# A change to a kernel

A Trainium2 kernel in raw Bass. Each change is traced through the code before it is run; then its result is given, and at the end why.

## The inputs

From the reference program:

~~~python
D_MODEL = 1024
BATCH = 1
SEQ = 256
DEPTH = 2
DEC_BATCH = 8
DEC_SEQ = 8
PAST_LEN = 1024
PAGE_SIZE = 128
HEAD_DIM = 64
ATTN_W = D_MODEL // 2
N_Q_HEADS = ATTN_W // HEAD_DIM
N_KV_HEADS = N_Q_HEADS // 4
Q_GROUP = N_Q_HEADS // N_KV_HEADS
KV_W = N_KV_HEADS * HEAD_DIM
WINDOW = 128
BLOCK = 128
ROT_DIM = HEAD_DIM // 4
ROPE_THETA = 500000.0
SSM_W = D_MODEL - ATTN_W
SSM_GROUP_CH = 16
N_SSM_GROUPS = SSM_W // SSM_GROUP_CH
SSM_STATE = 64
DT_MIN = 1e-3
DT_MAX = 1e-1
MIX_W = ATTN_W + SSM_W
IN_W = ATTN_W + 2 * KV_W + ATTN_W + 2 * SSM_W
SPLIT_IDX = (ATTN_W, ATTN_W + KV_W, ATTN_W + 2 * KV_W, 2 * ATTN_W + 2 * KV_W,
             2 * ATTN_W + 2 * KV_W + SSM_W)
EPS = 1e-6
NEG_INF = -1e30
kernel_name = "hymba_swa_sink_s5_adaln_step"
~~~

The reference program's inputs, by name, type and shape:

~~~text
x_prompt: float32 [1, 256, 1024]
x_sample: float32 [8, 8, 1024]
cache_k: float32 [2, 8, 128, 2, 64]
cache_v: float32 [2, 8, 128, 2, 64]
state_ssm_re: float32 [2, 8, 32, 64]
state_ssm_im: float32 [2, 8, 32, 64]
c_prompt: float32 [1, 1024]
c_sample: float32 [8, 1024]
norm_g: float32 [2, 1024]
w_ada: float32 [2, 1024, 3072]
b_ada: float32 [2, 3072]
w_in: float32 [2, 1024, 2304]
attn_sinks: float32 [2, 8]
ssm_a_re: float32 [2, 32, 64]
ssm_a_im: float32 [2, 32, 64]
ssm_log_dt: float32 [2, 32]
ssm_b_re: float32 [2, 32, 64, 16]
ssm_b_im: float32 [2, 32, 64, 16]
ssm_c_re: float32 [2, 32, 16, 64]
ssm_c_im: float32 [2, 32, 16, 64]
ssm_d: float32 [2, 32, 16]
w_glu: float32 [2, 512, 512]
b_glu: float32 [2, 512]
w_out: float32 [2, 1024, 1024]
final_g: float32 [1024]
~~~

## The kernel

This version passes the check below. Parts that the changes do not touch are left out, as marked.

~~~python
from contextlib import ExitStack
import numpy as np
import concourse.bass as bass
from concourse import mybir
from concourse.alu_op_type import AluOpType as ALU
F32 = mybir.dt.float32
F32R = mybir.dt.float32r
ACT = mybir.ActivationFunctionType
AX = mybir.AxisListType
P = 128
D = 1024
KT = D // P
DEPTH = 2
SEQ = 256
NB = 8
T = 8
NS = NB * T
TOK = SEQ + NS
J = TOK // T
JP = SEQ // T
PAD = 16
NPAIR = 2 * J + PAD
HD = 64
NQ = 4
KV = 2
WIN = 128
COL_K, COL_V, COL_ZA, COL_U, COL_ZS = 512, 640, 768, 1280, 1792
NI = 16
GC = 16
NST = 64
G = 2 * NI
MT = 4
# ... lines 33 to 35 left out
CT = 1 + NB
# ... lines 37 to 53 left out
AROW = 32
# ... lines 55 to 58 left out
QUADS = ((("q1", 1, 0), ("za0", 1, 1), ("za2", 0, 4), ("zs0", 1, 2), ("zs3", 0, 5), ("out3", 1, 3)),
         (("za2", 1, 4), ("zs3", 1, 5)))
QUAD_LOADS = ({"q1": 0, "za2": 1, "zs0": 2, "zs3": 3, "glu1": 4, "out5": 5}, {"za0": 0, "glu1": 1})
# ... lines 62 to 68 stand in the diff
def chunk_units(x):
    return [f"ss{4 * x + n}" if x < 4 else f"gate{4 * x - 16 + n}" for n in range(4)]
# ... lines 71 to 80 left out
LAST_PROJ_JOBS = ["yT4", "yT5"]
LAST_JOBS = ["yT0", "yT1", "yT2", "rmsF", "yT3"]
# ... lines 83 to 89 stand in the diff
def work_jobs():
# ... lines 91 to 101 stand in the diff
        jobs += [(l, x) for x in (("kcT0", "kcT1", "rope3", "rope4", "vT", "K0") if l == 0 else
                                  ("kcT0", "kcT1", "K0", "rope3", "rope4", "vT"))]
        if ahead:
            jobs.append((l + 1, "at1"))
        jobs += [(l, x) for x in ("ktok", "sc00", "sc01", *[f"y{n}" for n in range(4)],
                                  "sc10", "sc11", "sc12", "sc13", "ss0", "ss1", "at4", "state")]
        if ahead:
            jobs.append((l + 1, "at2"))
        jobs += [(l, x) for x in ("PT0", "PT1", "PT2", "PT3", "at5", "PT4", "PT5", "PTc", "PTn", "pv0", "pv1", "pvs")]
        if ahead:
            jobs.append((l + 1, "at3"))
    return jobs + [(DEPTH, job) for job in LAST_JOBS]
# ... lines 114 to 141 left out
class Ring:
# ... lines 143 to 149 left out
    def bank(self, l, job):
        return self.banks[self._at(l, job)[0]]
# ... lines 152 to 154 left out
    def ready(self, l, job):
        b, k = self._at(l, job)
        return self._filled[b], k + 1
    def taken(self, l, job):
        b, k = self._at(l, job)
        return self._emptied[b], k + 1
    def filled(self, l, job):
        return self._filled[self._at(l, job)[0]]
    def emptied(self, l, job):
        return self._emptied[self._at(l, job)[0]]
class Steps:
    def __init__(self, eng, sem):
        self.eng, self.sem, self.n = eng, sem, 0
    def add(self, ins):
        self.n += 1
        ins.then_inc(self.sem, 1)
    def wait(self):
        self.eng.wait_ge(self.sem, self.n)
# ... lines 173 to 197 left out
def build(nc, a, out):
    ctx = ExitStack()
    with ctx:
        def sb(name, shape, dt=F32):
            return ctx.enter_context(nc.sbuf_tensor(name, shape, dt))
        def sem(name):
            return ctx.enter_context(nc.semaphore(name))
# ... lines 205 to 238 left out
        WB = R2[:, :].rearrange("p (n r i q) -> p n r i q", n=4, r=2, i=4)
# ... lines 240 to 244 left out
        h0 = R3[:, 1024:1024 + 2 * P].rearrange("p (r q) -> p r q", r=2)
# ... lines 246 to 268 left out
        stage = hn[:, :, :].rearrange("p a b -> p (a b)")[:, 0:4 * P].rearrange("p (n q) -> p n q", n=4)
        ga = sb("ga", [P, MT, TOK])
        gs = sb("gs", [P, MT, TOK])
# ... lines 272 to 278 left out
        epsb = sb("epsb", [P, 1])
        warm = sb("warm", [P, 1])
        sm = sb("sm", [P, 3, 5, 8])
# ... lines 282 to 334 left out
        kv_stored, state_stored, cache_copied, y_stored = (sem(n) for n in
                                                            ("kv_stored", "state_stored", "cache_copied", "y_stored"))
# ... lines 337 to 339 left out
        work = Ring(banks[3:8], [sem(f"work_filled{b}") for b in range(5)],
                    [sem(f"work_emptied{b}") for b in range(5)], work_jobs())
        def normed_at(l, k):
            return (norm_done, l * (KT - 1) + k + 1) if k < KT - 1 else work.taken(l, "rb")
# ... lines 344 to 349 stand in the diff
        ssm_exp = sem("ssm_exp")
        ssm_val = sem("ssm_val")
# ... lines 352 to 363 left out
        max_ready, p_exp, p_ready = sem("max_ready"), sem("p_exp"), sem("p_ready")
# ... lines 365 to 371 left out
        def _(sp):
# ... lines 373 to 375 left out
            def load(l, unit):
# ... lines 377 to 384 left out
                elif kind in ("q", "za"):
                    for kv in reversed(range(KV)):
                        c0 = (0 if kind == "q" else COL_ZA) + kv * NQ * HD + m * HD
                        src = a["w_in"][l, :, c0:c0 + HD].rearrange("(k p) c -> p k c", p=P)
# ... lines 389 to 393 left out
                elif kind == "glu":
                    src = a["w_glu"][l, :, m * 2 * P:(m + 1) * 2 * P].rearrange("(k p) c -> p k c", p=P)
                    sp.dma_start(dst.rearrange("p (k c) -> p k c", k=MT), src).then_inc(landed, 16)
                else:
                    for kv in range(KV):
                        r0 = kv * NQ * HD
                        src = a["w_out"][l, r0:r0 + NQ * HD, m * P:(m + 1) * P].rearrange("(k p) c -> p k c", p=HD)
                        sp.dma_start(tiles[kv * HD:(kv + 1) * HD, 0:MT, :], src).then_inc(landed, 16)
                    src = a["w_out"][l, MT * P:, m * P:(m + 1) * P].rearrange("(k p) c -> p k c", p=P)
                    sp.dma_start(tiles[:, MT:KT, :], src).then_inc(landed, 16)
            def caches(l):
# ... lines 405 to 408 left out
                for r, name in enumerate(("state_ssm_re", "state_ssm_im")):
                    src = a[name][own].rearrange("o b (i h) p -> (o b i) (h p)", h=2)
# ... lines 411 to 415 left out
            def skew(l, s):
                if s == 0:
                    sp.wait_ge(zeros_set, 4)
                    sp.wait_ge(*work.taken(l, "K0"))
# ... lines 420 to 438 left out
            def y_turns(l):
                for n in range(4):
                    sp.wait_ge(*work.taken(l, f"y{n}"))
# ... lines 442 to 444 left out
                sp.wait_ge(y_out, (l + 1) * 128)
                sp.wait_ge(skew_in, (l + 1) * 2 * T * 16)
# ... lines 447 to 452 stand in the diff
                    .then_inc(vcache_in, 16)
            sp.dma_start(crow[0:1, :], a["c_prompt"]).then_inc(cond_in, 16)
# ... lines 455 to 488 left out
            for own, unit in UNITS[14:]:
# ... lines 490 to 498 left out
                if unit in QUAD_LOADS[l]:
                    load_quad(l, QUAD_LOADS[l][unit])
# ... lines 501 to 512 stand in the diff
                return nc.tensor.matmul(out_, lhsT, rhs, start=start, stop=stop, skip_group_check=free)
            pe.wait_ge(const_in, 16)
# ... lines 515 to 535 left out
            def turn_inputs_B():
                pe.wait_ge(b_in, 16 * 2)
                for n in range(2):
                    b = proj.bank(0, f"BT{n}")
                    for c in range(8):
                        src = Braw[:, n * 8 + c:2048:GC]
# ... lines 542 to 572 left out
                    ins = mm(work.bank(l, "rb")[:, tile * P:tile * P + rows],
                             rstd[0:rows, 0, tile:tile + 1].to_broadcast([rows, P]), ident[0:rows, 0:rows], True, True)
                ins.then_inc(work.filled(l, "rb"), 1)
            def modulation(l, unit):
# ... lines 577 to 581 left out
                src = place(l, unit)
# ... lines 583 to 617 left out
            def project_two(l, jobs, tiles, together):
                for job, k in [(job, k) for k in tiles for job in jobs] if together else \
                        [(job, k) for job in jobs for k in tiles]:
                    if k == 0:
                        pe.wait_ge(used_of(l, job), uses_at(l, job))
                        pe.wait_ge(*proj.room(l, job))
                    if together or job == jobs[0]:
                        pe.wait_ge(h_ready, l * KT + k + 1)
                    o, cols = proj.bank(l, job)[:, 0:TOK], slice(k * P, (k + 1) * P)
                    ins = hi_passes(o, job, k, cols, k, k == 0)
                    if k == KT - 1:
                        ins.then_inc(hi_used, 1)
                    ins = lo_pass(o, job, k, cols, k, k == KT - 1)
                    if k == KT - 1:
                        ins.then_inc(proj.filled(l, job), 1)
            def rope(l, n):
# ... lines 634 to 637 left out
                pe.wait_ge(*proj.taken(l, f"q{n}" if n < 4 else "k"))
                mm(work.bank(l, job)[:, 0:TOK], rot, qraw[:, n % 2, :], True, True).then_inc(work.filled(l, job), 1)
            def turn_B(l, n):
                job, r, q = f"WB{n}", n % 2, n // 2
                pe.wait_ge(*work.room(l, job))
                pe.wait_ge(wb_ready, l * 8 + n + 1)
                b = work.bank(l, job)
                for i in range(4):
                    ins = nc.tensor.transpose(b[:, i * P:(i + 1) * P], WB[:, q, r, i, :], ident)
                ins.then_inc(work.filled(l, job), 1)
            def values(l):
                pe.wait_ge(*proj.taken(l, "v"))
# ... lines 650 to 654 left out
            for l in range(DEPTH):
                if l == 0:
                    pe.wait_ge(*work.taken(0, "cT"))
                    for m in range(4):
                        modulation(0, f"ss{m}")
                    sum_squares(0, "rms", 1)
# ... lines 661 to 664 left out
                            turn_modulation(0, 0)
                    turn_inputs_B()
# ... lines 667 to 685 stand in the diff
                    turn_B(l, n)
                for m in range(2, 4):
                    project(l, f"u{m}")
                for n in TURNED_AFTER[l].get("u3", ()):
                    turn_B(l, n)
                for m in range(4):
# ... lines 692 to 695 left out
                    for n in TURNED_AFTER[l].get(f"q{m}", ()):
                        turn_B(l, n)
                    if m == 2:
                        pe.wait_ge(h0_in, l * 32 + 32)
                        pe.wait_ge(*work.room(l, "h0"))
                        for r in range(2):
                            ins = nc.tensor.transpose(work.bank(l, "h0")[:, r * P:(r + 1) * P], h0[:, r, :], ident)
                        ins.then_inc(work.filled(l, "h0"), 1)
# ... lines 704 to 706 left out
                for n in range(8):
                    job, r, q = f"S{n}", n % 2, n // 2
                    pe.wait_ge(*work.room(l, job))
                    pe.wait_ge(*work.taken(l, f"WB{n}"))
# ... lines 711 to 721 left out
                def kernels():
                    pe.wait_ge(g_ready, l + 1)
                    pe.wait_ge(blocks_set, 2)
                    pe.wait_ge(*work.room(l, "K0"))
                    for n in range(4):
                        for r in range(2):
                            for q in range(4):
                                i = 4 * q + n
                                ins = mm(work.bank(l, "K0")[q * 2 * GC:(q + 1) * 2 * GC, n * P:(n + 1) * P],
                                         Bblk[:, r, i].rearrange("p h c -> p (h c)"),
                                         Gm[:, r, i, 0:T].rearrange("p t c -> p (t c)"), r == 0, r == 1, True)
                    ins.then_inc(work.filled(l, "K0"), 1)
                if l:
                    kernels()
                project(l, "k")
                rope(l, 3)
# ... lines 738 to 747 stand in the diff
                pe.wait_ge(*work.room(l, "ktok"))
                pe.wait_ge(*work.taken(l, "rope4"))
# ... lines 750 to 755 left out
                for kv in range(KV):
                    rows = slice(kv * HD, (kv + 1) * HD)
# ... lines 758 to 831 left out
                def turn_probabilities(tiles):
                    for n in tiles:
# ... lines 834 to 836 left out
                        for i in range(NQ):
                            src = P0[:, kv, i, :] if n < 2 else P1[:, kv, i, (n // 2 - 1) * P:(n // 2) * P]
# ... lines 839 to 941 left out
        def _(act):
# ... lines 943 to 957 left out
            def inputs_B():
                for n in range(2):
                    act.wait_ge(*proj.ready(0, f"BT{n}"))
                    src = proj.bank(0, f"BT{n}")[:, :].rearrange("p (c w) -> p w c", c=8)
# ... lines 962 to 968 left out
            def inputs_C():
                for n in range(4):
                    l, r = n // 2, n % 2
                    act.wait_ge(*work.ready(0, f"CT{n}"))
                    for h in range(2):
                        rows = slice(h * NST, (h + 1) * NST)
                        src = work.bank(0, f"CT{n}")[rows, :].rearrange("p (i h c) -> p i h c", h=2, c=GC)[:, :, h, :]
# ... lines 976 to 980 left out
                step.wait()
# ... lines 982 to 987 left out
            fn(zz[:, 3, :], rowsT[:, P + 2 * W:P + 3 * W], ACT.Exp).then_inc(ssm_val, 1)
            act.wait_ge(ssm_exp, 2)
            fn(zz[:, 6, :], zz[:, 4, :], ACT.Exp).then_inc(ssm_val, 1)
            def hi_part(l, n):
                unit = DENSE[n]
                act.wait_ge(loaded_of(l, unit), loads_at(l, unit))
                if n >= HL or l:
                    act.wait_ge(hi_used, l * len(DENSE) + n - HL + 1)
                fn(w_hi[:, n % HL, :], place(l, unit), ACT.Copy).then_inc(hi_done, 1)
            def root(l, job):
                act.wait_ge(*work.ready(l, job))
                fn(rstd[:, 0, 0:3], work.bank(l, job)[:, 0:3], ACT.Sqrt, bias=epsb[:, 0:1]).then_inc(rstd_raw, 1)
            act.wait_ge(mean_set, 3)
            def modulation_rows(l, x):
                unit = f"ss{4 * x + 3}" if x < 4 else f"gate{4 * x - 13}"
                act.wait_ge(used_of(l, unit), uses_at(l, unit))
                n = AM_JOBS.index((l, f"am{x}"))
                if n:
                    before, job = AM_JOBS[n - 1]
                    act.wait_ge(*work.ready(before, f"at{job[2:]}"))
                fn(arow_of(l, x), ada.bank(l, f"am{x}")[:, :], ACT.Copy).then_inc(ada.emptied(l, f"am{x}"), 1)
            def fetch_table():
                step.add(fn(warm[:, 0:1], epsb[:, 0:1], ACT.Sqrt))
# ... lines 1011 to 1016 stand in the diff
                    ssm_sines()
                    modulation_rows(0, 1)
# ... lines 1019 to 1036 stand in the diff
                        if k >= 2:
                            act.wait_ge(h_ready, l * KT + k - 1)
                        fn(hf[:, k % 2, 0:SEQ], xn(k)[:, 0:SEQ], ACT.Identity,
                           scale=mod[:, KT + k, 0:1], bias=mod[:, k, 0:1]).then_inc(hp_done, 1)
                    for k in (pair, pair + 1):
                        act.wait_ge(hs_done, l * KT + k + 1)
                        act.wait_ge(hp_done, l * KT + k + 1)
                        fn(h_hi[:, k, :], hf[:, k % 2, :], ACT.Copy).then_inc(hhi_done, 1)
                for m in range(4):
                    act.wait_ge(*proj.ready(l, f"u{m}"))
                    fn(u_sb[:, m], proj.bank(l, f"u{m}")[:, 0:TOK].rearrange("p (j t) -> p t j", t=T), ACT.Copy)\
                        .then_inc(proj.emptied(l, f"u{m}"), 1)
                    hi_part(l, m + 2)
                    act.wait_ge(*proj.taken(l, f"u{m}"))
                    act.dma_start(u_dram[m * 8:(m + 1) * 8].rearrange("g c t j -> (g c) (t j)"),
                                  u_sb[:, m].rearrange("p t j -> p (t j)")).then_inc(u_out, 16)
                    if (l, m) == (0, 1):
# ... lines 1054 to 1056 left out
                        for h in range(2):
                            rows = slice(h * NST, (h + 1) * NST)
                            fn(Bblk[rows, :, :, h, :], Bbar[rows], ACT.Copy).then_inc(blocks_set, 1)
                    for n in TURNED_AFTER[l].get(f"u{m}", ()):
                        turned_B(n)
                def raw_rows(n, job):
                    act.wait_ge(*proj.ready(l, job))
                    if n >= 2:
                        act.wait_ge(*work.taken(l, f"rope{n - 2}"))
                    fn(qraw[:, n % 2, :], proj.bank(l, job)[:, 0:TOK], ACT.Copy).then_inc(proj.emptied(l, job), 1)
# ... lines 1067 to 1078 left out
                for n in range(8):
                    job, r, q = f"S{n}", n % 2, n // 2
                    act.wait_ge(*work.ready(l, job))
                    for h in range(2):
                        rows = slice(h * NST, (h + 1) * NST)
                        src = work.bank(l, job)[rows, 0:4 * NPAIR].rearrange(
# ... lines 1085 to 1090 left out
                for n in range(2):
                    act.wait_ge(*work.ready(l, f"kcT{n}"))
                    fn(kcT[:, 4 * n:4 * n + 4, :], work.bank(l, f"kcT{n}")[:, :].rearrange("p (b w) -> p b w", b=4),
                       ACT.Copy).then_inc(work.emptied(l, f"kcT{n}"), 1)
                def kernel_rows():
                        act.wait_ge(*work.ready(l, "K0"))
                        for q in range(4):
                            ins = fn(Ksb[0:2 * GC, 4 * q:4 * q + 4, :],
                                     work.bank(l, "K0")[q * 2 * GC:(q + 1) * 2 * GC, :].rearrange("p (n x) -> p n x", n=4),
                                     ACT.Copy)
                            if q == 3:
                                ins.then_inc(work.emptied(l, "K0"), 1)
                            else:
                                step.add(ins)
                        step.wait()
# ... lines 1106 to 1108 left out
                hi_part(l, 10)
                raw_rows(5, "v")
                hi_part(l, 11)
                act.wait_ge(*work.ready(l, "vT"))
                step.add(fn(vtok[:, 0:2, :], work.bank(l, "vT")[:, 0:2 * P].rearrange("p (n q) -> p n q", n=2), ACT.Copy))
                fn(vtok[0:NS, 2, :], work.bank(l, "vT")[0:NS, 2 * P:3 * P], ACT.Copy).then_inc(work.emptied(l, "vT"), 1)
                def gate(n, job):
                    act.wait_ge(*proj.ready(l, job))
                    if n >= 2:
                        before = f"za{n - 2}" if n - 2 < 4 else f"zs{n - 6}"
# ... lines 1119 to 1131 stand in the diff
                step.wait()
                act.wait_ge(*work.taken(l, "ktok"))
                for prompt, sample, src, new in ((out[2], out[6], ktok, 1), (out[3], out[7], vtok, 2)):
                    act.dma_start(prompt[own].rearrange("o b w v d -> (o b w) (v d)"), src[:, new - 1, :])\
                        .then_inc(kv_stored, 16)
                    act.dma_start(sample[own, :, WIN - T:WIN].rearrange("o b t v d -> (o b) t (v d)"),
                                  src[0:NS, new, :]).then_inc(kv_stored, 16)
                for m in range(2, 4):
                    gate(m, f"za{m}")
# ... lines 1141 to 1155 stand in the diff
                    act.wait_ge(*work.ready(l, f"y{n}"))
                    src = work.bank(l, f"y{n}")[:, 0:4 * NPAIR].rearrange("p (q x) -> p q x", q=4)[:, :, 0:2 * J]
                    fn(Ysb[:, 8 * n:8 * n + 8, :].rearrange("p (q h) j -> p q (h j)", h=2), src, ACT.Copy).then_inc(work.emptied(l, f"y{n}"), 1)
                def gelu_square(m):
                    act.wait_ge(y1_ready, l * MT + m + 1)
                    if m >= 2:
                        act.wait_ge(yg_ready, l * MT + m - 1)
                    fn(ge[:, m % 2, :], ycp[:, m, :], ACT.Square).then_inc(y_sq, 1)
                def gelu_tanh(m):
                    act.wait_ge(y_arg, l * MT + m + 1)
                    fn(ge[:, m % 2, :], ge[:, m % 2, :], ACT.Tanh, scale=GELU_A * GELU_B).then_inc(y_tanh, 1)
                def gelu_hi(m):
                    act.wait_ge(yg_ready, l * MT + m + 1)
                    fn(h_hi[:, MT + m, :], yg[:, m, :], ACT.Copy, scale=0.5).then_inc(yghi, 1)
                def turned_probabilities(n):
                    act.wait_ge(*work.ready(l, f"PT{n}"))
                    fn(PT[:, n // 2, n % 2, :], work.bank(l, f"PT{n}")[:, :], ACT.Copy)\
                        .then_inc(work.emptied(l, f"PT{n}"), 1)
                for n in range(4):
                    act.wait_ge(*work.taken(l, f"y{n}"))
                for t in range(0, T, 2):
                    act.dma_start(y_dram[:, :, t, :].rearrange("g c j -> c g j"), Ysb[t * GC:(t + 1) * GC])\
# ... lines 1178 to 1212 stand in the diff
                act.wait_ge(state_stored, (l + 1) * 64)
                modulation_rows(l, 5)
                hi_part(l, 19)
                for n in range(4):
                    turned_probabilities(n)
                for pair in ((0, 1), (2, 3)):
                    for m in pair:
                        act.wait_ge(*proj.ready(l, f"glu{m}"))
                        if m < 2:
                            act.wait_ge(*proj.taken(l, f"zs{2 + m}"))
                        else:
                            act.wait_ge(gated, l * MT + m - 1)
                        fn(ez[:, m % 2, :], proj.bank(l, f"glu{m}")[:, 0:TOK], ACT.Tanh, scale=0.5,
                           bias=hbglu[:, l, m:m + 1]).then_inc(proj.emptied(l, f"glu{m}"), 1)
# ... lines 1227 to 1231 left out
                fn(PTc, work.bank(l, "PTc")[:, :].rearrange("p (v b q) -> p v b q", v=KV, b=2), ACT.Copy)\
                    .then_inc(work.emptied(l, "PTc"), 1)
                act.wait_ge(*work.ready(l, "PTn"))
                fn(PTn[0:NS], work.bank(l, "PTn")[0:NS, :].rearrange("p (v b q) -> p v b q", v=KV, b=2), ACT.Copy)\
                    .then_inc(work.emptied(l, "PTn"), 1)
                for m in range(MT):
                    act.wait_ge(gated, l * MT + m + 1)
                    fn(h_hi[:, MT + m, :], gs[:, m, :], ACT.Copy, scale=0.125).then_inc(mixhi, 1)
                hi_part(l, 21)
                for job, toks in (("pv0", slice(0, P)), ("pv1", slice(P, SEQ)), ("pvs", slice(SEQ, TOK))):
                    act.wait_ge(*work.taken(l, job))
# ... lines 1243 to 1279 left out
        def _(dve):
# ... lines 1281 to 1348 left out
            def lo_part(l, n):
                unit = DENSE[n]
                dve.wait_ge(hi_done, l * len(DENSE) + n + 1)
                if n >= HL or l:
                    before, old = (l, DENSE[n - HL]) if n >= HL else (l - 1, DENSE[n - HL])
                    if old.startswith("glu"):
                        dve.wait_ge(*proj.ready(before, f"glu{2 * int(old[3:]) + 1}"))
                    else:
                        dve.wait_ge(*proj.ready(before, old))
                tt(w_lo[:, n % HL, :], place(l, unit), w_hi[:, n % HL, :].bitcast(F32), ALU.subtract)\
                    .then_inc(used_of(l, unit), 1)
# ... lines 1360 to 1363 left out
            def modulation_of(l, x):
                c = (ADA_SS + ADA_GATE)[x]
                dst = mod[:, 4 * c:4 * c + 4, :]
                dve.wait_ge(*work.ready(l, f"at{x}"))
                src = work.bank(l, f"at{x}")[:, :].rearrange("p (q j c) -> p q c j", j=4, c=AROW)[:, :, 0:CT, :]
                v.tensor_reduce(dst, src, AX.X, ALU.add).then_inc(work.emptied(l, f"at{x}"), 1)
                dve.wait_ge(*work.taken(l, f"at{x}"))
                bias = small[:, l, S_BADA + 4 * c:S_BADA + 4 * c + 4].unsqueeze(2).to_broadcast([P, 4, CT])
                if c in (2, 3):
                    own(tt(dst, dst, bias, ALU.add))
                    g = small[:, l, S_G + 4 * (c - 2):S_G + 4 * (c - 1)].unsqueeze(2).to_broadcast([P, 4, CT])
                    stt(dst, dst, 1.0, g, ALU.add, ALU.mult).then_inc(mod_ready, 1)
                else:
                    tt(dst, dst, bias, ALU.add).then_inc(mod_ready, 1)
# ... lines 1378 to 1453 left out
            def carriers(q):
                i0, shape = 4 * q, [P, 4, T + 1, GC]
                t = scan[:, :, :].rearrange("p n x -> p (n x)")[:, 0:4 * (T + 1) * GC].rearrange(
                    "p (i s c) -> p i s c", i=4, s=T + 1)
                t2 = pt[:, :, :].rearrange("p n x -> p (n x)")[:, 0:4 * (T + 1) * GC].rearrange(
                    "p (i s c) -> p i s c", i=4, s=T + 1)
                re, im = (Gm[:, r, i0:i0 + 4] for r in range(2))
                def A(ap):
                    return ap[:, i0:i0 + 4, :].unsqueeze(3).to_broadcast(shape)
                def C(ap):
                    return ap[:, i0:i0 + 4, :].unsqueeze(2).to_broadcast(shape)
                step.add(tt(im, A(Asd[:, 1]), C(Csb[:, 0, 0]), ALU.mult))
                step.add(tt(t, A(Apow[:, 0, 1]), C(Csb[:, 0, 1]), ALU.mult))
                own(tt(t2, A(Apow[:, 0, 0]), C(Cdif), ALU.mult))
                own(tt(re, im, t, ALU.add))
                if q < 3:
                    own(tt(im, im, t2, ALU.add))
                else:
                    tt(im, im, t2, ALU.add).then_inc(g_ready, 1)
                    dve.wait_ge(g_ready, 1)
            step.wait()
            own(ts(hbglu[:, :, :], small[:, :, S_BGLU:S_BGLU + MT], 0.5, None, ALU.mult))
            for l in range(DEPTH):
# ... lines 1477 to 1494 left out
                for pair in range(0, KT, 2):
# ... lines 1496 to 1502 left out
                    dve.wait_ge(mod_ready, (2 if pair < 4 else 4) if l == 0 else l * 6 + 4)
# ... lines 1504 to 1508 left out
                    step.wait()
# ... lines 1510 to 1516 left out
                if l == 0:
                    inputs_scaled()
                    for m in range(4):
                        lo_part(0, m + 2)
                        turned_inputs(m)
                    dve.wait_ge(sinks_turned, 1)
                    dve.wait_ge(sinks_in, 48)
                    cp(small[:, :, S_SINKS:S_SINKS + KV],
# ... lines 1525 to 1530 stand in the diff
                        lo_part(l, m + 2)
                def rope(n):
                    job = f"rope{n}"
                    if n:
                        dve.wait_ge(*work.taken(l, f"rope{n - 1}"))
                    dve.wait_ge(*proj.taken(l, f"q{n}" if n < 4 else "k"))
# ... lines 1537 to 1539 left out
                    if n < 4:
                        step.add(tt(qT[:, n, :], rt[:, 0, 0:SEQ], rt[:, 1, 0:SEQ], ALU.add))
                        tt(qs[:, :, n, :], samples(rt[:, 0, :]), samples(rt[:, 1, :]), ALU.add)\
                            .then_inc(work.emptied(l, job), 1)
                    else:
                        tt(kT[:, :], rt[:, 0, :], rt[:, 1, :], ALU.add).then_inc(work.emptied(l, job), 1)
                lo_part(l, 6)
                for m in range(3):
                    if m < 2:
                        lo_part(l, 7 + m)
                    else:
                        dve.wait_ge(*work.ready(l, "h0"))
# ... lines 1552 to 1564 stand in the diff
                dve.wait_ge(*work.taken(l, "h0"))
                dve.wait_ge(*work.taken(l, "S7"))
                step.wait()
# ... lines 1568 to 1579 left out
                def silu(n, job, dst):
                    dve.wait_ge(gate_tanh, l * 8 + n + 1)
                    stt(dst, ez[:, n % 2, :], 1.0, proj.bank(l, job)[:, 0:TOK], ALU.add, ALU.mult).then_inc(proj.emptied(l, job), 1)
# ... lines 1583 to 1588 left out
                for k in range(1, JP // 2):
# ... lines 1590 to 1593 left out
                    step.wait()
                    own(tt(rec[:, 0], rec[:, 0], wide[:, :, :, k], ALU.add))
                    own(tt(fin[:, :, 0, :] if last else Hst[:, :, :, 2 * k + 2], rec[:, 0], rec[:, 1], ALU.add))
                    if k == 3:
                        lo_part(l, 11)
                        rope(4)
                    if k in GATES_AT:
# ... lines 1601 to 1606 stand in the diff
                own(tt(Hst[:, :, :, 1:JP:2], Hst[:, :, :, 1:JP:2], prod, ALU.add))
                for h in range(2):
                    rows = slice(h * NST, (h + 1) * NST)
# ... lines 1610 to 1612 left out
                step.add(tt(part[0], Hst[:, :, :, JP:J], b8, ALU.mult))
                own(tt(part[1], Hst[:, ::-1, :, JP:J], b8i, ALU.mult))
# ... lines 1615 to 1622 stand in the diff
                def masked(job, dst, mask, n):
                    dve.wait_ge(*work.ready(l, job))
                    src = work.bank(l, job)[:, 0:n * dst.shape[2]].rearrange("p (i k) -> p i k", i=n)
                    tt(dst, src, mask, ALU.add).then_inc(work.emptied(l, job), 1)
                def maximum(g):
                    buf, n = ((P0, NQ), (P1, NQ), (Ps, 2))[g]
                    job = ("sc01", "sc13", "ss1")[g]
                    dve.wait_ge(*work.taken(l, job))
                    x = KV * n
                    sink = (cur[:, S_SINKP:S_SINKP + 8] if g < 2
                            else cur[:, S_SINKS:S_SINKS + KV].unsqueeze(2).to_broadcast([P, KV, 2]))
# ... lines 1634 to 1639 left out
                def normalize(g):
                    buf, n = ((P0, NQ), (P1, NQ), (Ps, 2))[g]
                    x = KV * n
                    dve.wait_ge(p_exp, l * 3 + g + 1)
                    own(tt(sm[:, g, 2, 0:x], sm[:, g, 2, 0:x], sm[:, g, 3, 0:x], ALU.add))
                    own(v.reciprocal(sm[:, g, 4, 0:x], sm[:, g, 2, 0:x]))
                    r = sm[:, g, 4, 0:x].rearrange("p (v i) -> p v i", v=KV).unsqueeze(3)\
                        .to_broadcast([P, KV, n, buf.shape[3]])
                    tt(buf, buf, r, ALU.mult).then_inc(p_ready, 1)
# ... lines 1649 to 1664 left out
                def gelu_product(m):
                    dve.wait_ge(y_tanh, l * MT + m + 1)
                    stt(yg[:, m, :], ge[:, m % 2, :], 1.0, ycp[:, m, :], ALU.add, ALU.mult).then_inc(yg_ready, 1)
                def gelu_lo(m):
# ... lines 1669 to 1685 stand in the diff
                gelu_product(0)
# ... lines 1687 to 1705 stand in the diff
                        dve.wait_ge(*proj.taken(l, f"glu{m}"))
                        own(stt(e, e, 1.0, yg[:, m, :], ALU.add, ALU.mult))
                        dst = gs[:, m, :].rearrange("p (j t) -> p t j", t=T)
# ... lines 1709 to 1714 stand in the diff
                        .then_inc(mix_ready, 1)
                heads = (("pv0", slice(0, P)), ("pv1", slice(P, SEQ)), ("pvs", slice(SEQ, TOK)))
                for job, toks in heads:
                    dve.wait_ge(*work.ready(l, job))
                    if job != "pvs":
                        tt(ga[:, :, toks], work.bank(l, job)[:, :].rearrange("p (i q) -> p i q", i=NQ), ga[:, :, toks],
                           ALU.mult).then_inc(work.emptied(l, job), 1)
                    else:
                        g4 = ga[:, :, toks].rearrange("p i (b t) -> p i b t", b=NB)
                        tt(g4, work.bank(l, job)[:, 0:NS * NQ].rearrange("p (b i t) -> p i b t", b=NB, i=NQ), g4,
                           ALU.mult).then_inc(work.emptied(l, job), 1)
                lo_part(l, 21)
                for n, (job, toks) in enumerate(heads):
                    dve.wait_ge(*work.taken(l, job))
# ... lines 1729 to 1732 left out
                for m in range(8):
# ... lines 1734 to 1740 left out
                    tt(rt[:, 0, 0:NS].rearrange("p (b t) -> p b t", b=NB), samples(b[:, 0:TOK]),
                       per_sample(2 * KT + m), ALU.mult).then_inc(proj.emptied(l, job), 1)
                    dve.wait_ge(*proj.taken(l, job))
# ... lines 1744 to 1869 left out
~~~

## The check

Each version is built for the chip and then run in the instruction-level simulator with its race detector on. The run must end, and the outputs must be finite and agree with the reference within bounds. A version can fail by a data race, a semaphore race, a deadlock, NaN or inf, wrong values, a read of memory that it has not written, or a refusal by the build. The simulator fills memory that was never written with NaN and refuses most reads of bytes that still belong to an earlier tile.

## Change 1, to the kernel above

~~~diff
--- before.py
+++ after.py
@@ -62,7 +62,7 @@
 EARLY = (["ss0", "ss1", "u0", "u1"], ["u2", "u3", "u0", "u1"])
 EARLY_AT = "out3"
 CACHES_AT = "q1"
-SKEW_AT = (["zs1"] * T,
+SKEW_AT = (["zs0"] * T,
            ["za1", "za1", "za2", "za2", "za3", "za3", "zs0", "zs0"])
 GATES_AT = (8, 12)
 HL = 2
@@ -83,7 +83,7 @@
 AM_JOBS = [(0, f"am{x}") for x in range(4)] + [(own, f"am{x}") for own, x in CHUNKS]
 ADA_JOBS = AM_JOBS[:4] + [(0, "sinks")] + AM_JOBS[4:]
 TURNED_AFTER = ({"u3": (0, 1, 2, 3), "q0": (4, 5), "q1": (6,), "q2": (7,)},
-                {"rms": (0, 1, 2, 3), "u1": (4, 5), "q1": (6,), "q2": (7,)})
+                {"out7": (0, 1), "rms": (2, 3), "rb": (4, 5), "u1": (6, 7)})
 def proj_jobs():
     return ([(0, "BT0"), (0, "BT1")] + [(l, job) for l in range(DEPTH) for job in PROJ_LAYER]
             + [(DEPTH, job) for job in LAST_PROJ_JOBS])
@@ -91,11 +91,14 @@
     jobs = [(0, "cT")] + [(0, f"xT{k}") for k in range(4)] + [(0, "rowsT")] + [(0, f"xT{k}") for k in range(4, KT)]
     for l in range(DEPTH):
         ahead = l + 1 < DEPTH
-        jobs += [(l, "rms"), (l, "rb")]
         if l == 0:
+            jobs += [(l, "rms"), (l, "rb")]
             jobs += [(0, f"at{x}") for x in range(4)] + [(0, f"CT{n}") for n in range(4)]
-        jobs += [(l, x) for x in ("WB0", "WB1", "WB2", "WB3", "WB4", "WB5", "rope0", "WB6", "rope1", "WB7", "h0",
-                                  "rope2")]
+            jobs += [(l, x) for x in ("WB0", "WB1", "WB2", "WB3", "WB4", "WB5", "rope0", "WB6", "rope1", "WB7", "h0",
+                                      "rope2")]
+        else:
+            jobs += [(l, x) for x in ("WB0", "WB1", "rms", "WB2", "WB3", "rb", "WB4", "WB5", "WB6", "WB7", "rope0",
+                                      "rope1", "h0", "rope2")]
         if ahead:
             jobs.append((l + 1, "at0"))
         jobs += [(l, f"S{n}") for n in range(8)]
@@ -344,6 +347,7 @@
         def output_ring(n):
             return proj if f"yT{n}" in LAST_PROJ_JOBS else work
         dve_step, act_step, pool_step = sem("dve_step"), sem("act_step"), sem("pool_step")
+        staged = sem("staged")
         silu_c, silu_r = sem("silu_c"), sem("silu_r")
         sinks_in = sem("sinks_in")
         ldt_wide = sem("ldt_wide")
@@ -447,6 +451,14 @@
                 for m in range(MT):
                     sp.dma_start(ycp[:, m, :], y_dram[m * 8:(m + 1) * 8].rearrange("g c t j -> (g c) (t j)"))\
                         .then_inc(y_back, 16)
+            def states(l):
+                own = slice(l, l + 1)
+                sp.wait_ge(staged, (l + 1) * 2)
+                for r in range(2):
+                    sp.dma_start(out[8 + r][own].rearrange("o b (i h) p -> (o b i) (h p)", h=2), stage[:, r, :])\
+                        .then_inc(state_stored, 16)
+                    sp.dma_start(out[4 + r][own].rearrange("o b (i h) p -> (o b i) (h p)", h=2), stage[0:NI, 2 + r, :])\
+                        .then_inc(state_stored, 16)
             def cached_values(l):
                 sp.wait_ge(*work.ready(l, "y3"))
                 sp.dma_start(vc, a["cache_v"][l:l + 1].rearrange("o b w v d -> w (o b) (v d)"))\
@@ -501,12 +513,14 @@
                 if unit == "zs3":
                     y_turns(l)
                     cached_values(l)
+                    states(l)
                 if unit == CACHES_AT:
                     caches(l)
                 for s in range(T):
                     if SKEW_AT[l][s] == unit:
                         skew(l, s)
             sp.wait_ge(cache_copied, DEPTH * 32)
+            sp.wait_ge(state_stored, DEPTH * 64)
         @block.tensor
         def _(pe):
             def mm(out_, lhsT, rhs, start, stop, free=False):
@@ -667,19 +681,24 @@
                     turn_modulation(0, 1)
                     for m in range(8, 12):
                         modulation(0, f"ss{m}")
-                    project_two(0, ("u0", "u1"), range(4), True)
                     for m in range(12, 16):
                         modulation(0, f"ss{m}")
                         if m == 13:
                             turn_modulation(0, 2)
+                    project_two(0, ("u0", "u1"), range(2), True)
                     turn_modulation(0, 3)
+                    project_two(0, ("u0", "u1"), range(2, 4), True)
                     project_two(0, ("u0", "u1"), range(4, KT), False)
                     turn_inputs_C()
                     turn_sinks()
                 else:
+                    for n in TURNED_AFTER[l]["out7"]:
+                        turn_B(l, n)
                     sum_squares(l, "rms", l + 1)
+                    for n in TURNED_AFTER[l]["rms"]:
+                        turn_B(l, n)
                     spread_root(l)
-                    for n in TURNED_AFTER[l]["rms"]:
+                    for n in TURNED_AFTER[l]["rb"]:
                         turn_B(l, n)
                     project_two(l, ("u0", "u1"), range(KT), True)
                 for n in TURNED_AFTER[l].get("u1", ()):
@@ -738,10 +757,10 @@
                 project(l, "v")
                 rope(l, 4)
                 values(l)
+                if l == 0:
+                    kernels()
                 project(l, "za0")
                 modulations(l, "za0")
-                if l == 0:
-                    kernels()
                 project(l, "za1")
                 if l + 1 < DEPTH:
                     turn_modulation(l + 1, 1)
@@ -1011,6 +1030,13 @@
             fetch_table()
             for l in range(DEPTH):
                 step.restart()
+                def turned_B(n):
+                    act.wait_ge(*work.ready(l, f"WB{n}"))
+                    src = work.bank(l, f"WB{n}")[:, :].rearrange("p (i q) -> p i q", i=4)
+                    fn(WB[:, n // 2, n % 2], src, ACT.Copy)\
+                        .then_inc(work.emptied(l, f"WB{n}"), 1)
+                for n in TURNED_AFTER[l].get("out7", ()):
+                    turned_B(n)
                 root(l, "rms")
                 if l == 0:
                     modulation_rows(0, 0)
@@ -1019,18 +1045,12 @@
                     inputs_B()
                     hi_part(0, 0)
                     hi_part(0, 1)
-                def turned_B(n):
-                    act.wait_ge(*work.ready(l, f"WB{n}"))
-                    src = work.bank(l, f"WB{n}")[:, :].rearrange("p (i q) -> p i q", i=4)
-                    fn(WB[:, n // 2, n % 2], src, ACT.Copy)\
-                        .then_inc(work.emptied(l, f"WB{n}"), 1)
+                    modulation_rows(0, 2)
                 for pair in range(0, KT, 2):
                     if l == 0 and pair == 4:
-                        modulation_rows(0, 2)
                         modulation_rows(0, 3)
-                    if pair < 6:
-                        for n in TURNED_AFTER[l].get("rms", ())[pair:pair + 2]:
-                            turned_B(n)
+                    for n in TURNED_AFTER[l].get({0: "rms", 2: "rb"}.get(pair), ()):
+                        turned_B(n)
                     act.wait_ge(mod_ready, (2 if pair < 4 else 4) if l == 0 else l * 6 + 4)
                     for k in (pair, pair + 1):
                         act.wait_ge(*normed_at(l, k))
@@ -1119,13 +1139,13 @@
                         act.wait_ge(*proj.taken(l, before))
                     fn(ez[:, n % 2, :], proj.bank(l, job)[:, 0:TOK], ACT.Tanh, scale=0.5).then_inc(gate_tanh, 1)
                 own = slice(l, l + 1)
+                if l == 0:
+                    kernel_rows()
                 for m in range(2):
                     gate(m, f"za{m}")
                     if m == 0 and l + 1 < DEPTH:
                         modulation_rows(l + 1, 1)
                     hi_part(l, 12 + m)
-                    if (l, m) == (0, 0):
-                        kernel_rows()
                 act.wait_ge(*work.ready(l, "ktok"))
                 step.add(fn(ktok[:, 0, :], work.bank(l, "ktok")[:, 0:P], ACT.Copy))
                 fn(ktok[0:NS, 1, :], work.bank(l, "ktok")[0:NS, P:2 * P], ACT.Copy).then_inc(work.emptied(l, "ktok"), 1)
@@ -1141,15 +1161,16 @@
                     hi_part(l, 12 + m)
                     if m == 2:
                         modulation_rows(l, 4)
-                def exponentials(g):
+                def exponentials(g, heads=range(KV)):
                     buf, n = ((P0, NQ), (P1, NQ), (Ps, 2))[g]
                     act.wait_ge(max_ready, l * 3 + g + 1)
-                    for v in range(KV):
+                    for v in heads:
                         for i in range(n):
                             x = v * n + i
                             fn(buf[:, v, i, :], buf[:, v, i, :], ACT.Exp, scale=SCALE, bias=sm[:, g, 1, x:x + 1],
                                accum_out=sm[:, g, 2, x:x + 1])
-                    fn(sm[:, g, 3, 0:KV * n], sm[:, g, 3, 0:KV * n], ACT.Exp).then_inc(p_exp, 1)
+                    if KV - 1 in heads:
+                        fn(sm[:, g, 3, 0:KV * n], sm[:, g, 3, 0:KV * n], ACT.Exp).then_inc(p_exp, 1)
                 exponentials(0)
                 act.wait_ge(fin_ready, l + 1)
                 for n in range(4):
@@ -1178,35 +1199,32 @@
                         .then_inc(y_out, 16)
                 act.wait_ge(*work.ready(l, "at4"))
                 act.wait_ge(*work.ready(l, "state"))
-                step.add(fn(stage[:, 0:2, :], work.bank(l, "state")[:, 0:2 * P].rearrange("p (r q) -> p r q", r=2), ACT.Copy))
+                fn(stage[:, 0:2, :], work.bank(l, "state")[:, 0:2 * P].rearrange("p (r q) -> p r q", r=2), ACT.Copy)\
+                    .then_inc(staged, 1)
                 fn(stage[0:NI, 2:4, :], work.bank(l, "state")[0:NI, 2 * P:4 * P].rearrange("p (r q) -> p r q", r=2),
-                   ACT.Copy).then_inc(work.emptied(l, "state"), 1)
-                step.wait()
-                act.wait_ge(*work.taken(l, "state"))
-                for r in range(2):
-                    act.dma_start(out[8 + r][own].rearrange("o b (i h) p -> (o b i) (h p)", h=2), stage[:, r, :])\
-                        .then_inc(state_stored, 16)
-                    act.dma_start(out[4 + r][own].rearrange("o b (i h) p -> (o b i) (h p)", h=2), stage[0:NI, 2 + r, :])\
-                        .then_inc(state_stored, 16)
-                exponentials(1)
+                   ACT.Copy).then_inc(staged, 1)
+                act.wait_ge(staged, (l + 1) * 2)
+                step.add(fn(warm[:, 0:1], epsb[:, 0:1], ACT.Copy))
                 gate(4, "zs0")
                 hi_part(l, 16)
+                gelu_square(0)
+                gelu_square(1)
+                exponentials(1, (0,))
+                gelu_tanh(0)
+                gelu_tanh(1)
+                gate(5, "zs1")
+                hi_part(l, 17)
                 if l + 1 < DEPTH:
                     act.wait_ge(state_stored, (l + 1) * 64)
                     modulation_rows(l + 1, 2)
-                gelu_square(0)
-                gelu_square(1)
-                exponentials(2)
-                gate(5, "zs1")
-                hi_part(l, 17)
-                gelu_tanh(0)
-                gelu_tanh(1)
                 gelu_square(2)
                 gelu_square(3)
+                exponentials(1, (1,))
+                gelu_tanh(2)
+                gelu_tanh(3)
                 gate(6, "zs2")
                 hi_part(l, 18)
-                gelu_tanh(2)
-                gelu_tanh(3)
+                exponentials(2)
                 gate(7, "zs3")
                 for m in range(MT):
                     gelu_hi(m)
@@ -1525,6 +1543,7 @@
                        ada.bank(0, "sinks")[:, 0:DEPTH * KV].rearrange("p (l s) -> p l s", l=DEPTH))\
                         .then_inc(ada.emptied(0, "sinks"), 1)
                     outputs_summed()
+                    carriers(0)
                     dve.wait_ge(rest_in, 16)
                 else:
                     for m in range(4):
@@ -1552,13 +1571,12 @@
                         cp(Hst[:, :, :, JP:J], work.bank(l, "h0")[:, 0:2 * P].rearrange(
                             "p (r b i) -> p r i b", r=2, b=NB)).then_inc(work.emptied(l, "h0"), 1)
                     rope(m)
-                    if l == 0:
-                        carriers(m)
                 lo_part(l, 9)
                 if l + 1 < DEPTH:
                     modulation_of(l + 1, 0)
                 if l == 0:
-                    carriers(3)
+                    for q in range(1, 4):
+                        carriers(q)
                 step.add(v.memset(Hst[:, :, :, 0:1], 0.0))
                 for h in range(2):
                     step.add(v.memset(Hblk[h * NST:(h + 1) * NST, :, :, 1 - h, :], 0.0))
@@ -1601,6 +1619,8 @@
                         n = GATES_AT.index(k)
                         silu(n, f"za{n}", ga[:, n, :])
                         lo_part(l, 12 + n)
+                        if n == 1 and l + 1 < DEPTH:
+                            modulation_of(l + 1, 1)
                 step.add(tt(Hst[:, :, :, 1:JP:2], Hst[:, :, :, 0:JP:2], a8, ALU.mult))
                 own(tt(prod, Hst[:, ::-1, :, 0:JP:2], a8i, ALU.mult))
                 own(tt(Hst[:, :, :, 1:JP:2], Hst[:, :, :, 1:JP:2], even, ALU.add))
@@ -1615,8 +1635,6 @@
                 own(tt(part[0], part[0], Ssb[:, :, :, JP:J], ALU.add))
                 tt(fin[:, :, 1:1 + NB, :].rearrange("p r b i -> p r i b"), part[0], part[1], ALU.add)\
                     .then_inc(fin_ready, 1)
-                if l + 1 < DEPTH:
-                    modulation_of(l + 1, 1)
                 for n in (2, 3):
                     silu(n, f"za{n}", ga[:, n, :])
                     lo_part(l, 12 + n)
@@ -1669,17 +1687,17 @@
                     dve.wait_ge(yghi, l * MT + m + 1)
                     stt(h_lo[:, MT + m, :], yg[:, m, :], 0.5, h_hi[:, MT + m, :].bitcast(F32), ALU.mult,
                         ALU.subtract).then_inc(yglo, 1)
-                silu(4, "zs0", gs[:, 0, :])
-                lo_part(l, 16)
-                modulation_of(l, 4)
                 dve.wait_ge(y_back, (l + 1) * 64)
                 dve.wait_ge(kv_stored, (l + 1) * 64)
                 for m in range(MT):
                     stt(ycp[:, m, :], u_sb[:, m].rearrange("p t j -> p (t j)"), cur[:, S_D + m:S_D + m + 1],
                         ycp[:, m, :], ALU.mult, ALU.add).then_inc(y1_ready, 1)
+                silu(4, "zs0", gs[:, 0, :])
+                lo_part(l, 16)
                 dve.wait_ge(y1_ready, (l + 1) * MT)
                 gelu_argument(0)
                 gelu_argument(1)
+                modulation_of(l, 4)
                 normalize(0)
                 silu(5, "zs1", gs[:, 1, :])
                 lo_part(l, 17)
@@ -1687,19 +1705,18 @@
                 gelu_product(1)
                 gelu_argument(2)
                 gelu_argument(3)
-                normalize(1)
                 silu(6, "zs2", gs[:, 2, :])
                 lo_part(l, 18)
+                gelu_product(2)
+                gelu_product(3)
                 if l + 1 < DEPTH:
                     modulation_of(l + 1, 2)
-                gelu_product(2)
-                gelu_product(3)
+                normalize(1)
                 silu(7, "zs3", gs[:, 3, :])
                 for m in range(MT):
                     gelu_lo(m)
                 lo_part(l, 19)
                 normalize(2)
-                modulation_of(l, 5)
                 for pair in ((0, 1), (2, 3)):
                     for m in pair:
                         e = ez[:, m % 2, :]
@@ -1709,6 +1726,7 @@
                         tt(dst, dst, e.rearrange("p (t j) -> p t j", t=T), ALU.mult).then_inc(gated, 1)
                     if pair[0] == 0:
                         lo_part(l, 20)
+                        modulation_of(l, 5)
                 for m in range(MT):
                     dve.wait_ge(mixhi, l * 7 + 1 + m)
                     stt(h_lo[:, MT + m, :], gs[:, m, :], 0.125, h_hi[:, MT + m, :].bitcast(F32), ALU.mult, ALU.subtract)\
~~~

### Trace

1. The diff in order.
 - `SKEW_AT[0]` moves from `zs1` to `zs0` (SP queue, K0 wait).
 - `TURNED_AFTER[1]` gets keys out7, rms, rb and u1. `work_jobs` reorders layer 1's work ring to match.
 - New semaphore `staged`. New SP function `states(l)` stores `stage` and runs at `zs3`, with a final wait on `state_stored`.
 - PE: layer 0 `ss12..15` move ahead of the u0/u1 tiles, layer 1 `turn_B` is redistributed, and layer 0 `kernels()` goes before za0.
 - ACT: `turned_B` moves up, `modulation_rows(0,2)` comes earlier, `kernel_rows` goes before gate za0, and `exponentials` takes heads.
 - ACT: the `state` copies increment `staged`, a `warm` copy is added, and the gelu and gate order changes.
 - DVE: `carriers`, `modulation_of` 1, 2, 4 and 5, `silu(4)`, `normalize(1)` and the gelu products move.

2. Does layer 1's ring order match PE's order? The list is WB0, WB1, rms, WB2, WB3, rb, WB4, WB5, WB6, WB7, rope0, rope1, h0, rope2. PE issues `turn_B` 0,1, then `sum_squares`, 2,3, `spread_root`, 4,5, project u0/u1, then 6,7. ACT empties WB0 and WB1 before `root`, 2,3 at pair 0, 4,5 at pair 2, and 6,7 after u1. With five banks, rb follows WB0, WB4 follows WB1, WB6 follows WB2 and rope0 follows rb. Each is emptied by something that does not need the later job. This order closes. The writer behind `wb_ready` is left out.

3. Layer 0 modulation. ACT runs `modulation_rows(0,2)` before pair 0. It needs at1 ready, and PE issues `turn_modulation(0, 1)` before ss8..11. Row 3 at pair 4 needs at2, which PE issues at m == 13 without waiting on `h_ready`. PE then takes tiles 0 and 1 (`h_ready` 1, 2), turns at3, then takes tiles 2 and 3. ACT reaches pair 4 through DVE's `h_ready` 1 and 2, and neither needs PE's tiles. No cycle appears.

4. K0 in layer 0. The ring has rope4, vT, K0, at1, ktok, and PE now issues rope 4, values, kernels, za0, za1, at1: same order. K0 follows kcT0 in its bank, and ACT empties kcT0 earlier. `g_ready` comes from `carriers(3)`, after `lo_part(l, 9)` and `modulation_of(l + 1, 0)` on DVE, neither of which waits on K0. ACT's `kernel_rows` now precedes gate za0, as PE's order does. SP's skew at zs0 waits for K0 taken; that needs weights up to za1, not zs1. Closed on the printed lines.

5. `carriers(0)` now follows `outputs_summed()`. It writes `scan`, `pt` and part of `Gm`, and reads `Asd`, `Apow`, `Csb` and `Cdif`. Whether these are settled there depends on left-out lines. Inside the function, `own` closes each product before the sum that reads it, and `g_ready` still comes only after q = 3.

6. `exponentials(1, (0,))` then `(1,)`: the final Exp with `p_exp` runs only if `KV - 1 in heads`, with KV = 2, so only in the second call. `p_exp` still gets one increment per group, in order 0, 1, 2, and `normalize(1)` waits for l*3+2. No miscount.

7. Gelu order. ACT does squares 0,1 and tanh 0,1, and DVE supplies arguments 0,1 before `modulation_of(l, 4)`. Squares 2,3 need `yg_ready` 1 and 2, from `gelu_product` 0 and 1 after silu zs1. ACT has issued gate 5 before squares 2,3, so this closes. `silu(4)` now follows `y_back` on DVE; ACT's gate 4 does not depend on it. Gate 6 needs zs0 taken, which `silu(4)` gives.

8. The `state` bank. Old lines: the second stage copy did `.then_inc(work.emptied(l, "state"), 1)`, then `act.wait_ge(*work.taken(l, "state"))`. New lines: both copies do `.then_inc(staged, 1)`, then `act.wait_ge(staged, (l + 1) * 2)`, then `step.add(fn(warm[:, 0:1], epsb[:, 0:1], ACT.Copy))`. For l = 0 `staged` goes 0, 1, 2 and the wait passes. SP's `states(0)` waits for 2 and issues 4 stores, so `state_stored` reaches 64. That side is sound.
 Who now increments `work.emptied(0, "state")`? `Steps.add` does `ins.then_inc(self.sem, 1)`, the step semaphore only. No added line in SP, PE or DVE names that increment. A search of the changed ranges finds none, and before the change ACT's copy supplied it, once per job.

9. Consequence, by count. `taken` gives `self._emptied[b], k + 1`: one increment per job of a bank. `Ring(banks[3:8], ...)` has five banks. With rotation in list order, state is 0, at2 1, PT0 2, PT1 3, PT2 4 and PT3 5, so PT3 comes next in state's bank. If state is job k there, `emptied` stops at k, while PT3 needs k + 1 for room. PE's wait for PT3 never passes. PE's queue then never reaches PT4, PT5, PTc, PTn or pv0, and ACT's `turned_probabilities(3)` waits on `ready` for PT3.

10. Could another assignment in the left-out `_at` avoid this? The semaphore counts are per bank, and the missing increment shifts every later job there. Printed `turn_B` takes `work.room(l, job)` for WB0 to WB7 of layer 1, eight jobs over the ring, and `work.taken(l, "rb")` is waited on too. Some such wait in that bank falls one short. A late increment cannot fill the gap, since the next job's emptying depends on its own fill.

11. Does some race come sooner? `stage` aliases `hn`. SP's store waits for `staged`, and ACT waits for `state_stored` 64 before `modulation_rows(l + 1, 2)`, and again later. SP reaches `states(0)` after `y_turns` and `cached_values`, whose inputs y0..y3 precede state. No printed race precedes the stall.

12. Weighing: the reorderings close or rest on left-out lines. The lost `emptied` increment for `state` holds on every schedule and stops PE in layer 0 at about PT3. The forecast is a hang.

Verdict before the run: it deadlocks (chance of passing: 4 in 100).

### Result

The version deadlocked.

~~~text
DeadlockException: Deadlock detected!
simulate(): machine quiescent with 30 timeline(s) still parked — deadlock:
  core 0 I-1627: parked on SemWait { wait: SyncWait { sync_type: semaphore, id: 165, ant_name: Some("work_emptied2"), wait_mode: sem_ge_imm, wait_value: Some(13), wait_reg: None }, receive_overhead_ns: 29 }
  core 0 I-256: parked on SemWait { wait: SyncWait { sync_type: semaphore, id: 208, ant_name: Some("gated"), wait_mode: sem_ge_imm, wait_value: Some(4), wait_reg: None }, receive_overhead_ns: 0 }
  core 0 I-3812: parked on SemWait { wait: SyncWait { sync_type: semaphore, id: 160, ant_name: Some("work_filled2"), wait_mode: sem_ge_imm, wait_value: Some(14), wait_reg: None }, receive_overhead_ns: 8 }
  core 0 I-5009: parked on SemWait { wait: SyncWait { sync_type: semaphore, id: 154, ant_name: Some("proj_emptied0"), wait_mode: sem_ge_imm, wait_value: Some(11), wait_reg: None }, receive_overhead_ns: 7 }
[cut]
~~~

## Trying a fix

Steps 8 and 9 found this fault. The printed ring puts `state` at index 62 and `PT3` at 67, both in bank 2: `work_emptied2` stops at 12, below `PT3`'s 13, so `work_filled2` never reaches 14. The increment must follow both stage copies, so it goes on the `warm` copy.

~~~diff
--- before.py
+++ after.py
@@ -1205,5 +1205,6 @@
                    ACT.Copy).then_inc(staged, 1)
                 act.wait_ge(staged, (l + 1) * 2)
-                step.add(fn(warm[:, 0:1], epsb[:, 0:1], ACT.Copy))
+                fn(warm[:, 0:1], epsb[:, 0:1], ACT.Copy).then_inc(work.emptied(l, "state"), 1)
+                act.wait_ge(*work.taken(l, "state"))
                 gate(4, "zs0")
                 hi_part(l, 16)
~~~

The `warm` copy is issued after the wait for both `staged` increments, so its completion safely frees the bank, once per layer. The added `taken` wait is met by that copy alone and keeps the write of `warm` ordered before later ACT work, as the step count did. Every later bank 2 count is then whole. The risk is a second fault behind the stall, in the moved `carriers` or in the new order of the later jobs. Chance of passing: 85 in 100.

The patched version passed the check.

The run confirms that the missing increment was the only fault the check saw; the patched version was not run on a chip. The patch cures the fault and keeps the change. Its `taken` wait makes ACT wait for the `warm` copy before gate 4, an overlap given up. The forecast likens that wait to the step count, which orders nothing until a `step.wait()`. The increment without the wait was not tested, so the wait is not proven necessary.

## Why change 1 failed

The rule comes from the code: `taken` demands `k + 1` increments of a bank, so each job of the ring owes its bank exactly one. Before the change the second `stage` copy paid it with `.then_inc(work.emptied(l, "state"), 1)`. The debugging page of the Trainium skill lists unsatisfiable semaphore waits as a cause of hangs, so a chip would hang too (not run).

The trace in hindsight. The forecast was right, by the real cause. Step 8 decided it by finding no increment left for `work.emptied(0, "state")`, and step 9 named `PT3` as the job that stalls. Step 9 assumed plain rotation, since `_at` is left out; the message's counts on bank 2 fit it. Step 5 rested on left-out lines about `Asd`, `Apow`, `Csb` and `Cdif`, and step 2 left the writer behind `wb_ready` open. Since the patched version keeps those orders and passed, it settles both doubts for the simulator. No second fault showed.

To carry over. When a hand-over to another queue gets its own new semaphore, list every wait the replaced increment served, including the ring's room count for the next job in the same bank, and check that each still has a source.
